# A change to a kernel

A Trainium2 kernel in raw Bass. Each change is traced through the code before it is run; then its result is given, and at the end why.

## The inputs

From the reference program:

~~~python
D_MODEL = 1024
BATCH = 1
SEQ = 2048
DEPTH = 1
CHUNK = 64
Q_BLOCK = 128
N_MEM = 256
EPS = 1e-6
ROPE_THETA = 500000.0
SB_HEADS = 8
SB_HEAD_DIM = D_MODEL // 16
SB_WIDTH = SB_HEADS * SB_HEAD_DIM
DF_HEADS = 4
DF_QK_DIM = D_MODEL // 32
DF_V_DIM = 2 * DF_QK_DIM
DF_WIDTH = DF_HEADS * DF_V_DIM
DF_ROT_DIMS = DF_QK_DIM // 4
MEM_HEADS = 4
MEM_HEAD_DIM = D_MODEL // 16
MEM_WIDTH = MEM_HEADS * MEM_HEAD_DIM
MIX_WIDTH = SB_WIDTH + DF_WIDTH + MEM_WIDTH
PROJ_SIZES = (SB_WIDTH, SB_WIDTH, SB_WIDTH, SB_WIDTH,
              2 * DF_HEADS * DF_QK_DIM, 2 * DF_HEADS * DF_QK_DIM,
              DF_WIDTH, DF_WIDTH,
              MEM_WIDTH, MEM_WIDTH)
PROJ_WIDTH = sum(PROJ_SIZES)
kernel_name = 'hymba_stickbreak_diffattn_memxattn_block'
_drawn_inputs = setup_inputs
def setup_inputs(seed: int = 0) -> dict:
    key = jax.random.key(seed)
    ks = jax.random.split(key, 12)
    f32 = jnp.float32
    x = jax.random.normal(ks[0], (BATCH, SEQ, D_MODEL), f32)
    mem = jax.random.normal(ks[1], (BATCH, N_MEM, D_MODEL), f32)
    offset = jax.random.randint(ks[2], (BATCH, 1), 0, 4096, dtype=jnp.int32)
    positions = (offset + jnp.arange(SEQ, dtype=jnp.int32)[None, :]).astype(jnp.int32)
    w_in = jax.random.normal(ks[3], (DEPTH, D_MODEL, PROJ_WIDTH), f32) * D_MODEL ** -0.5
    w_mem_kv = jax.random.normal(ks[4], (DEPTH, D_MODEL, 2 * MEM_WIDTH), f32) * D_MODEL ** -0.5
    w_out = jax.random.normal(ks[5], (DEPTH, MIX_WIDTH, D_MODEL), f32) * MIX_WIDTH ** -0.5
    g_pre = 1.0 + 0.02 * jax.random.normal(ks[6], (DEPTH, D_MODEL), f32)
    g_post = 1.0 + 0.02 * jax.random.normal(ks[7], (DEPTH, D_MODEL), f32)
    g_mem = 1.0 + 0.02 * jax.random.normal(ks[8], (DEPTH, D_MODEL), f32)
    g_subln = 1.0 + 0.02 * jax.random.normal(ks[9], (DEPTH, DF_V_DIM), f32)
    df_lambda = 0.1 * jax.random.normal(ks[10], (DEPTH, 4, DF_QK_DIM), f32)
    return {'x': x, 'mem': mem, 'positions': positions, 'w_in': w_in, 'w_mem_kv': w_mem_kv,
            'w_out': w_out, 'g_pre': g_pre, 'g_post': g_post, 'g_mem': g_mem,
            'g_subln': g_subln, 'df_lambda': df_lambda}
def setup_inputs(seed=0):
    import zlib
    import numpy as np
    out = dict(_drawn_inputs(seed))
    spreads = {}
    factors = {'g_post': 4.056, 'g_mem': 8.0, 'g_subln': 5.688, 'df_lambda': 4.744}
    for name, (base, spread) in spreads.items():
        noise = np.random.default_rng([zlib.crc32(name.encode()), seed]).standard_normal(out[name].shape)
        drawn = base * np.exp(spread * noise) if base else spread * noise
        out[name] = __import__('jax').numpy.asarray(drawn.astype(out[name].dtype))
    for name, factor in factors.items():
        out[name] = (out[name] * factor).astype(out[name].dtype)
    return out
~~~

## The kernel

This version passes the check below. Parts that the changes do not touch are left out, as marked.

~~~python
from contextlib import ExitStack
import math
import numpy as np
import concourse.bass as bass
from concourse import mybir
F32 = mybir.dt.float32
F32R = mybir.dt.float32r
BF16 = mybir.dt.bfloat16
I32 = mybir.dt.int32
ACT = mybir.ActivationFunctionType
ALU = mybir.AluOpType
AXX = mybir.AxisListType.X
P = 128
D = 1024
S = 2048
DC = D // P
SB = S // P
TQ = 512
NT = S // TQ
NMEM = 256
EPS = 1e-6
HD = 64
SB_H, DF_H, M_H = 8, 4, 4
DQ = 32
V_W = (SB_H + DF_H) * HD
WIDE, NARROW = 256, 128
N_V, N_G = V_W // WIDE, D // WIDE
C_SB = N_V + N_G
C_MK = C_SB + SB_H
C_M = C_MK + 4
C_DF = C_M + M_H // 2
NEG = -1e30
Z_MAX = 44.0
THETA = 500000.0
LAMBDA_INIT = 0.8 - 0.6 * math.exp(-0.3 * 0)
SB_STEPS = [(t, kb, max(0, kb - 4 * t)) for t in range(NT) for kb in range(4 * t + 4)]
N_ST = len(SB_STEPS)
SB_LAST = {t: max(i for i, s in enumerate(SB_STEPS) if s[0] == t) for t in range(NT)}
Z_BANK = (0, 1, 2, 3, 6)
PJ_BANK = (7, 6, 7, 7)
SB_PROJECT = ((1, 3), (2, 5), (3, 14))
SB_SPLIT = SB_PROJECT[-1][1] + 4
SB_MULS = [i for i, s in enumerate(SB_STEPS) if s[1] > 0]
DF_STEPS = [(t, kb, max(0, kb - 4 * t), m) for t in range(NT) for kb in range(4 * t + 4) for m in range(2)]
N_DF = len(DF_STEPS)
DF_UNITS = []
# ... lines 47 to 50 left out
N_UN = len(DF_UNITS)
def df_unit_range(t):
    idx = [u for u, x in enumerate(DF_UNITS) if x[1] == t]
    return idx[0], idx[-1] + 1
def df_order(final):
    out = [("u", u) for u in range(*df_unit_range(0))]
    step = 0
# ... lines 58 to 76 left out
DF_ORDER = {final: df_order(final) for final in (False, True)}
def build(nc, x, mem, positions, w_wide, w_narrow, w_out, g_pre, g_post, g_mem, g_subln,
          df_lambda, const_sq, const_col, out):
    ctx = ExitStack()
    with ctx:
        def sb(name, shape, dt, stack=ctx):
            return stack.enter_context(nc.sbuf_tensor(name, shape, dt))
        def sem(name):
            return ctx.enter_context(nc.semaphore(name))
        def dram(name, shape):
            return nc.dram_tensor(name, shape, F32, kind="Internal").ap()
# ... lines 88 to 104 left out
        ring = sb("ring", [P, 6, TQ], F32)
        v1 = sb("v1", [P, SB, HD + 1], F32)
        acc = sb("acc", [P, 2, 4, HD], F32)
        ps = ctx.enter_context(nc.psum_tensor("ps", [P, 8, 512], F32))
# ... lines 109 to 122 left out
                sb_s = sb("sb_s", [P, S], F32R, a)
                sb_ma = sb("sb_ma", [P, S], F32R, a)
                sb_mb = sb("sb_mb", [P, S], F32R, a)
                sp_hi = sb("sp_hi", [P, 2, TQ], F32R, a)
                sp_lo = sb("sp_lo", [P, 2, TQ], F32R, a)
# ... lines 128 to 154 left out
        def w_hi(cols, dc):
            return w_hl[:, dc * cols:(dc + 1) * cols]
        def w_lo(cols, dc):
            return w_hl[:, (DC + dc) * cols:(DC + dc + 1) * cols]
        def raw(cols, dc):
            return w_raw[:, dc * cols:(dc + 1) * cols]
# ... lines 161 to 164 left out
        def col(k, u, n=1):
            return small[:, 8 + 8 * k + 4 * u:8 + 8 * k + 4 * u + n]
# ... lines 167 to 173 left out
        pos_in, trig_ch, trig_val, trig_out = sem("pos_in"), sem("trig_ch"), sem("trig_val"), sem("trig_out")
        sp_ps, sp_act, sp_dve = sem("sp_ps"), sem("sp_act"), sem("sp_dve")
        sb_z, sb_e, sb_ln, sb_sp, sb_hi, sb_lo, sb_cum, sb_w, sb_o, sb_acc, sb_ch = (
            sem("sb_" + n) for n in ("z", "e", "ln", "sp", "hi", "lo", "cum", "w", "o", "acc", "ch"))
        sb_zero = sem("sb_zero")
        sb_v, sb_yout = sem("sb_v"), [sem("sb_yout0"), sem("sb_yout1")]
        mm_in, mm_sq, mm_ch, mm_ln, mm_y0, mm_h, mm_ps, mm_hi, mm_lo, mm_kv, mm_ka, mm_kd = (
            sem("mm_" + n) for n in ("in", "sq", "ch", "ln", "y0", "h", "ps", "hi", "lo", "kv", "ka", "kd"))
        m_pj, m_qhi, m_qlo = sem("m_pj"), sem("m_qhi"), sem("m_qlo")
# ... lines 183 to 201 left out
        v_rows = v_scr.rearrange("h (b p) d -> h p b d", p=P)
        w_raw_n = w_raw[:, 0:DC * NARROW]
        @block.sync
        def _(sp):
# ... lines 206 to 212 left out
            def load_x(t, u):
                sp.dma_start(xb[:, u, :], x[bass.ts(t, P), :]).then_inc(x_in[u], 16)
# ... lines 215 to 241 left out
            with sp.Fori(0, N_G - 1) as c:
                sp.wait_ge(w_lo_ok, c * DC + (N_V + 1) * DC)
                sp.dma_start(w_raw[:], w_wide[c + (N_V + 1)]).then_inc(w_raw_in, 16)
                store_gates(c)
            sp.wait_ge(w_lo_ok, C_SB * DC)
            sp.dma_start(w_raw_n, w_narrow[0]).then_inc(w_raw_in, 16)
            sp.wait_ge(trig_val, 2)
            sp.dma_start(rot_scr[0], turns[:]).then_inc(trig_out, 16)
            sp.dma_start(rot_scr[1], trig[:]).then_inc(trig_out, 16)
            store_gates(N_G - 1)
            for q in range(2):
                sp.wait_ge(vg_out[q], 1 + 32 * 4 * (N_V + N_G))
            sp.wait_ge(trig_out, 32)
            with sp.Fori(0, SB_H) as h:
                sp.wait_ge(sb_o, 1 + h * N_ST)
                sp.dma_start(v1[:, :, 0:HD], v_rows[h]).then_inc(sb_v, 16)
                sp.wait_ge(w_lo_ok, h * DC + (C_SB + 1) * DC)
                sp.dma_start(w_raw_n, w_narrow[h + 1]).then_inc(w_raw_in, 16)
                for t in range(NT):
                    sp.wait_ge(sb_acc, 1 + h * N_ST + (SB_LAST[t] + 1))
                    sp.dma_start(y_rows[t][:, :, bass.ts(h, HD)], acc[:, t % 2]).then_inc(sb_yout[t % 2], 16)
            sp.wait_ge(sb_acc, 1 + SB_H * N_ST)
            sp.dma_start(mem_g, g_mem.broadcast_to((P, D))).then_inc(mm_in, 16)
            sp.dma_start(mem_x, mem[0:P, :]).then_inc(mm_in, 16)
            sp.wait_ge(mm_h, 1)
            sp.dma_start(mem_x, mem[P:2 * P, :]).then_inc(mm_in, 16)
            for c in range(C_MK, C_M):
                sp.wait_ge(w_lo_ok, (c + 1) * DC)
                sp.dma_start(w_raw_n, w_narrow[c + 1 - C_SB]).then_inc(w_raw_in, 16)
            for p in range(2):
                sp.wait_ge(w_lo_ok, (C_M + p + 1) * DC)
                sp.dma_start(w_raw_n, w_narrow[C_M + p + 1 - C_SB]).then_inc(w_raw_in, 16)
                for qb in range(SB):
                    sp.wait_ge(m_y, p * SB + qb + 1)
                    c0 = (SB_H + DF_H + 2 * p) * HD
                    sp.dma_start(y_scr[qb * P:(qb + 1) * P, c0:c0 + 2 * HD].rearrange("p (a d) -> p a d", a=2),
                                 acc[:, qb % 2, 0:2, :]).then_inc(m_yout[qb % 2], 16)
            def differential(h, final):
                for n in range(NT):
                    sp.wait_ge(df_t1, 1 + h * NT + n)
                    sp.wait_ge(df_t2, 1 + h * NT + n)
                    sp.dma_start(w_raw[:, DC * NARROW:].rearrange("p (q s) -> p q s", q=2)[:, 0, :],
                                 rot_scr[0, :, n * TQ:(n + 1) * TQ]).then_inc(df_cs, 16)
                    sp.dma_start(w_raw[:, DC * NARROW:].rearrange("p (q s) -> p q s", q=2)[:, 1, :],
                                 rot_scr[1, :, n * TQ:(n + 1) * TQ]).then_inc(df_cs, 16)
                    if n == 0:
                        sp.wait_ge(df_o, 1 + h * N_DF)
                        sp.dma_start(v1[:, :, 0:HD], v_rows[h + SB_H]).then_inc(df_v, 16)
                if not final:
                    sp.wait_ge(w_lo_ok, h * DC + (C_DF + 1) * DC)
                    sp.dma_start(w_raw_n, w_narrow[h + (C_DF + 1 - C_SB)]).then_inc(w_raw_in, 16)
                for t in range(NT):
                    sp.wait_ge(df_yok, h * NT + (t + 1))
                    sp.dma_start(y_rows[t][:, :, bass.ds(h * HD + SB_H * HD, HD)], acc[:, t % 2]).then_inc(df_yout[t % 2], 16)
# ... lines 296 to 302 left out
            def load_y(t, u):
                sp.dma_start(yb[:, u, :], y_scr[bass.ts(t, P), :]).then_inc(o_in[u], 16)
                sp.dma_start(gb[:, u, :], gate_scr[bass.ts(t, P), :]).then_inc(o_in[u], 16)
            def load_xr(t, u):
                sp.dma_start(xr[:, u, :], x[bass.ts(t, P), :]).then_inc(o_xr[u], 16)
            def store(t, u):
                sp.wait_ge(o_fin, t + 1)
                sp.dma_start(out[bass.ts(t, P), :], ob[:, u, :]).then_inc(o_out[u], 16)
# ... lines 311 to 325 left out
        def _(pe):
# ... lines 327 to 353 left out
                            if b == 7 and r == 1 and dc < DC - 1:
                                mm.then_inc(w_free, 1)
                    mm.then_inc(vg_ps, 1)
            def project(c, n, bank, done):
                for dc in range(DC):
                    if n == 0:
                        pe.wait_ge(w_lo_ok, c * DC + (dc + 1))
                    cols = slice(n * TQ, (n + 1) * TQ)
                    pe.matmul(ps[:, bank, :], w_hi(NARROW, dc), ht_hi[:, dc, cols], start=(dc == 0), stop=False)
                    pe.matmul(ps[:, bank, :], w_hi(NARROW, dc), ht_lo[:, dc, cols], start=False, stop=False)
                    mm = pe.matmul(ps[:, bank, :], w_lo(NARROW, dc), ht_hi[:, dc, cols], start=False, stop=(dc == DC - 1))
                    if n == NT - 1 and dc < DC - 1:
                        mm.then_inc(w_free, 1)
                mm.then_inc(done, 1)
            def sb_scores(h, i):
                t, kb, j0 = SB_STEPS[i]
                if kb == 0:
                    pe.wait_ge(sp_act, h * 12 + 3 * (t + 1))
                    pe.wait_ge(sp_dve, h * 8 + 2 * (t + 1))
                if i >= 5:
                    pe.wait_ge(sb_w, h * N_ST + (i - 4))
                z = ps[:, Z_BANK[i % 5], j0 * P:TQ]
                cols = slice(t * TQ + j0 * P, (t + 1) * TQ)
                diag = kb >= 4 * t
                pe.matmul(z, sb_s[:, kb * P:(kb + 1) * P], sb_ma[:, cols], start=True, stop=False)
                mm = pe.matmul(z, sb_s[:, kb * P:(kb + 1) * P], sb_mb[:, cols], start=False, stop=True)
                if diag:
                    mm = pe.matmul(ps[:, Z_BANK[i % 5], j0 * P:(j0 + 1) * P], ident_b[:], sb_mask[:], start=False, stop=True,
                                   skip_group_check=True)
                mm.then_inc(sb_z, 1)
            def sb_sums(h, i):
                j0 = SB_STEPS[i][2]
                pe.wait_ge(sb_lo, h * N_ST + (i + 1))
                for part in (sp_hi, sp_lo):
                    mm = pe.matmul(ps[:, Z_BANK[i % 5], j0 * P:TQ], negtri[:], part[:, i % 2, j0 * P:TQ], start=False, stop=True,
                                   skip_group_check=True)
                mm.then_inc(sb_cum, 1)
            def sb_values(h, i):
                t, kb, j0 = SB_STEPS[i]
                if i == 0:
                    pe.wait_ge(sb_v, h * 16 + 16)
                pe.wait_ge(sb_acc, 1 + h * N_ST + max(0, i - 1))
                pe.wait_ge(sb_w, h * N_ST + (i + 1))
                for j in range(j0, 4):
                    mm = pe.matmul(ps[:, 4 + i % 2, j * (HD + 1):(j + 1) * (HD + 1)], ring[:, 3 + i % 2, j * P:(j + 1) * P],
                                   v1[:, kb, :], start=True, stop=True)
                mm.then_inc(sb_o, 1)
            pe.wait_ge(vg_ok, 8 * (N_V + N_G + 1))
            def stick(h, final):
                for i in range(N_ST + 4):
                    for n, at in SB_PROJECT:
                        if i == at:
                            if n >= 2:
                                pe.wait_ge(sp_act, h * 12 + 3 * (1 if n == 2 else 3))
                                pe.wait_ge(sp_dve, h * 8 + 2 * (1 if n == 2 else 3))
                            project(h + C_SB, n, PJ_BANK[n], sp_ps)
                    if i == N_ST and not final:
                        project(h + (C_SB + 1), 0, PJ_BANK[0], sp_ps)
                    if i < N_ST:
                        sb_scores(h, i)
                    if 3 <= i < N_ST + 3:
                        sb_sums(h, i - 3)
                    if i >= 4:
                        sb_values(h, i - 4)
            project(C_SB, 0, PJ_BANK[0], sp_ps)
            pe.wait_ge(sb_zero, 1)
            with pe.Fori(0, SB_H - 1) as h:
                stick(h, False)
            stick(SB_H - 1, True)
            for b in range(2):
                pe.wait_ge(mm_h, b + 1)
                for dc in range(DC):
# ... lines 426 to 534 left out
            def differential(h, final):
                for n in range(NT + 1):
                    if n < NT:
                        if n < 2:
                            pe.wait_ge(df_mx, 1 + h * N_UN)
                        else:
                            pe.wait_ge(df_x, h * NT + (n - 1))
                        project(h + C_DF, n, 2 + n % 2, df_pj)
                    if n >= 1:
                        k = n - 1
                        if k >= 2:
                            pe.wait_ge(df_t2, 1 + h * NT + (k - 1))
                        pe.wait_ge(df_x, h * NT + (k + 1))
                        pe.matmul(ps[:, k % 2, :], rotperm[:], ring[:, k % 2, :], start=True, stop=True).then_inc(df_px, 1)
                pe.wait_ge(df_rows0, h * 2 + 2)
                for what, k in DF_ORDER[final]:
                    if what == "u":
                        df_unit(h, k)
                    if what == "s":
                        df_scores(h, k)
                    if what == "p":
                        df_values(h, k)
# ... lines 557 to 595 left out
        def _(act):
            act.preload_act_table_set("natural_log_exp_and_others")
            def split_hi(c, cols, dc, free, whole=False):
                if dc == 0:
                    act.wait_ge(w_raw_in, c * 16 + 16)
                if free is not None:
                    done, value = free
                    if dc < DC - 1 and not whole:
                        act.wait_ge(w_free, c * (DC - 1) + (dc + 1 - (DC - 1)))
                    else:
                        act.wait_ge(done, value)
                nc.scalar.activation(w_hi(cols, dc), raw(cols, dc), ACT.Copy).then_inc(w_hi_ok, 1)
            def rsqrt_of(var, ln, y0, var_ok, n, ln_ok, y0_ok):
                act.wait_ge(var_ok, n)
                nc.scalar.activation(ln, var, ACT.Ln).then_inc(ln_ok, 1)
                act.wait_ge(ln_ok, n)
                nc.scalar.activation(y0, ln, ACT.Exp, scale=-0.5).then_inc(y0_ok, 1)
            def norm_square(t, u):
                act.wait_ge(x_in[u], (t - u) * 8 + 16)
                act.wait_ge(ht_ps, 1 + t - 1) if not isinstance(t, int) or t >= 2 else None
                nc.scalar.activation(hb[:, u, :], xb[:, u, :], ACT.Square, accum_out=col(0, u)).then_inc(x_sq, 1)
            def norm_hi(t, u):
                act.wait_ge(ht_ps, 1 + t + 1)
                for g in range(2):
                    nc.scalar.activation(ht_hi[:, 4 * g:4 * g + 4, bass.ts(t, P)],
                                         ps[:, 2 * u + g, :].rearrange("p (c s) -> p c s", c=4), ACT.Copy).then_inc(ht_hi_ok, 1)
# ... lines 622 to 646 left out
            def vg_last(c):
                return (vg_ps, c * 8)
            with act.Fori(0, N_V) as c:
                for b in range(8):
# ... lines 651 to 654 left out
                    act.wait_ge(vg_ps, c * 8 + (b + 1))
                    nc.scalar.activation(ring[:, b % 2, :], ps[:, b, :], ACT.Copy).then_inc(vg_ok, 1)
            def gates(c, cols):
                for b in range(8):
                    if b == 7:
                        for dc in range(DC):
                            split_hi(c + (N_V + 1), cols, dc, (vg_ps, c * 8 + (N_V * 8 + 8)), whole=cols == NARROW)
                    act.wait_ge(vg_ok, c * 8 + (N_V * 8 + 8 + b - 1))
                    act.wait_ge(vg_ps, c * 8 + (N_V * 8 + b + 1))
                    nc.scalar.activation(ring[:, 2 + b % 2, :], ps[:, b, :], ACT.Exp, scale=-1.0).then_inc(vg_e, 1)
            with act.Fori(0, N_G - 1) as c:
                gates(c, WIDE)
            gates(N_G - 1, NARROW)
            def sb_exp_z(h, i):
                j0 = SB_STEPS[i][2]
                if i >= 3:
                    act.wait_ge(sb_lo, h * N_ST + (i - 2))
                act.wait_ge(sb_z, h * N_ST + (i + 1))
                nc.scalar.activation(ring[:, i % 3, j0 * P:], ps[:, Z_BANK[i % 5], j0 * P:], ACT.Exp).then_inc(sb_e, 1)
            def sb_log(h, i):
                j0 = SB_STEPS[i][2]
                act.wait_ge(sb_e, h * N_ST + (i + 1))
                nc.scalar.activation(ring[:, i % 3, j0 * P:], ring[:, i % 3, j0 * P:], ACT.Ln, bias=1.0).then_inc(sb_ln, 1)
            def sb_exp_w(h, i):
                j0 = SB_STEPS[i][2]
                if i >= 2:
                    act.wait_ge(sb_o, 1 + h * N_ST + (i - 1))
                act.wait_ge(sb_cum, h * N_ST + (i + 1))
                nc.scalar.activation(ring[:, 3 + i % 2, j0 * P:], ps[:, Z_BANK[i % 5], j0 * P:], ACT.Exp).then_inc(sb_w, 1)
            act.wait_ge(trig_out, 32)
            for q in range(2):
                act.wait_ge(vg_out[q], 1 + 32 * 4 * (N_V + N_G))
            def sb_stack_hi(h, n, k):
                cols, bank = slice(n * TQ, (n + 1) * TQ), PJ_BANK[n]
                act.wait_ge(sp_ps, h * NT + (n + 1))
                if k == 0:
                    nc.scalar.activation(sb_ma[0:HD, cols], ps[0:HD, bank, :], ACT.Copy, scale=HD ** -0.5).then_inc(sp_act, 1)
                if k == 1:
                    nc.scalar.activation(sb_s[HD:P, cols], ps[HD:P, bank, :], ACT.Copy).then_inc(sp_act, 1)
                if k == 2:
                    nc.scalar.activation(sb_ma[HD:P, cols], ps[0:HD, bank, :], ACT.Copy, scale=HD ** -0.5).then_inc(sp_act, 1)
            def stick(h, final):
                for i in range(N_ST + 3):
                    if i == SB_PROJECT[0][1]:
                        for k in range(3):
                            sb_stack_hi(h, 1, k)
                    if 1 <= i <= N_ST:
                        sb_log(h, i - 1)
                    if i < N_ST:
                        sb_exp_z(h, i)
                    if i >= 3:
                        sb_exp_w(h, i - 3)
                    for n, at in SB_PROJECT[1:]:
                        if at <= i < at + 3:
                            sb_stack_hi(h, n, i - at)
                    if i == N_ST and not final:
                        for k in range(3):
                            sb_stack_hi(h + 1, 0, k)
                    if SB_SPLIT <= i < SB_SPLIT + DC:
                        split_hi(h + (C_SB + 1), NARROW, i - SB_SPLIT, (sp_ps, h * NT + NT))
            for k in range(3):
                sb_stack_hi(0, 0, k)
            with act.Fori(0, SB_H - 1) as h:
                stick(h, False)
            stick(SB_H - 1, True)
            for b in range(2):
                act.wait_ge(mm_in, 32 + 16 * b)
                if b:
# ... lines 723 to 725 left out
                if b:
                    act.wait_ge(mm_ch, 6)
                    nc.scalar.activation(col(2, 1), col(1, 1), ACT.Ln).then_inc(mm_ln, 1)
                    act.wait_ge(mm_ln, 2)
                    nc.scalar.activation(col(3, 1), col(2, 1), ACT.Exp, scale=-0.5).then_inc(mm_y0, 1)
                act.wait_ge(mm_ps, b + 1)
                for g in range(2):
                    nc.scalar.activation(mt_hi[:, 4 * g:4 * g + 4, b * P:(b + 1) * P],
                                         ps[:, g, :].rearrange("p (c s) -> p c s", c=4), ACT.Copy).then_inc(mm_hi, 1)
            for k in range(4):
                for dc in range(DC):
                    split_hi(C_MK + k + 1, NARROW, dc, (mm_kv, k + 1))
                act.wait_ge(mm_kv, k + 1)
                if k < 2:
                    nc.scalar.activation(km_hi[:, k, :], ps[:, 2 + k, 0:NMEM], ACT.Copy).then_inc(mm_ka, 1)
                else:
                    nc.scalar.activation(vm[:, :, (k - 2) * P:(k - 1) * P], ps[:, 2 * k:2 * k + 2, 0:P], ACT.Copy).then_inc(mm_ka, 1)
            for p in range(2):
                for n in range(NT):
# ... lines 745 to 774 left out
            def df_exp(h, i):
                j0 = DF_STEPS[i][2]
                act.wait_ge(df_o, 1 + h * N_DF + max(0, i - 2))
                act.wait_ge(df_z, h * N_DF + (i + 1))
                nc.scalar.activation(ring[:, i % 3, j0 * P:], ps[:, i % 2, j0 * P:], ACT.Exp, scale=DQ ** -0.5).then_inc(df_e, 1)
            def differential(h, final):
                for n in range(NT + 1):
                    if n < NT:
                        if n >= 2:
                            act.wait_ge(df_t1, 1 + h * NT + (n - 1))
                            act.wait_ge(df_px, h * NT + (n - 1))
                        act.wait_ge(df_pj, h * NT + (n + 1))
                        nc.scalar.activation(ring[:, n % 2, :], ps[:, 2 + n % 2, :], ACT.Copy).then_inc(df_x, 1)
                    if n >= 1:
                        df_place_hi(h, n - 1)
                for what, k in DF_ORDER[final]:
                    if what == "s":
                        df_exp(h, k)
                        if not final and 8 <= k < 8 + DC:
                            split_hi(h + (C_DF + 1), NARROW, k - 8, (df_pj, h * NT + NT))
                    if what == "l":
                        rsqrt_of(col(4, 0, 4), col(5, 0, 4), col(6, 0, 4), df_var, h * NT + (k + 1), df_ln, df_y0)
                    if what == "w":
                        act.wait_ge(wo_in[k % 2], 16 * (k // 2 + 1))
                        nc.scalar.activation(wo_hi[:, k, :], w_raw[:, (k % 2) * D:(k % 2 + 1) * D], ACT.Copy).then_inc(wo_hi_ok, 1)
# ... lines 800 to 831 left out
        def _(dve):
            def split_lo(c, cols, dc):
                dve.wait_ge(w_hi_ok, c * DC + (dc + 1))
                nc.vector.tensor_tensor(w_lo(cols, dc), raw(cols, dc), w_hi(cols, dc).bitcast(F32), ALU.subtract).then_inc(w_lo_ok, 1)
# ... lines 836 to 855 left out
            def norm_var(t, u):
                dve.wait_ge(x_sq, t + 1)
                nc.vector.tensor_scalar(col(1, u), col(0, u), 1.0 / D, EPS, ALU.mult, ALU.add).then_inc(x_var, 1)
            def norm_rows(t, u):
                dve.wait_ge(x_y0, t + 1)
                newton(col(1, u), col(3, u), col(4, u), col(5, u), x_nr, t * 4)
                nc.vector.scalar_tensor_tensor(out=hb[:, u, :], in0=xb[:, u, :], scalar=col(5, u), in1=gpre_b[:],
                                               op0=ALU.mult, op1=ALU.mult).then_inc(h_rows, 1)
# ... lines 864 to 913 left out
            def gates(c, cols):
                for b in range(8):
                    if b == 7:
                        for dc in range(DC):
                            split_lo(c + (N_V + 1), cols, dc)
                    e = ring[:, 2 + b % 2, :]
                    dve.wait_ge(vg_e, c * 8 + (b + 1))
                    nc.vector.tensor_scalar(e, e, 1.0, None, ALU.add).then_inc(vg_ch, 1)
                    dve.wait_ge(vg_ch, c * 16 + (2 * b + 1))
                    nc.vector.reciprocal(e, e).then_inc(vg_ch, 1)
                    dve.wait_ge(vg_out[b % 2], 1 + c * 128 + (128 * N_V + 32 * (b // 2)))
                    dve.wait_ge(vg_ch, c * 16 + (2 * b + 2))
                    nc.vector.tensor_tensor(ring[:, b % 2, :], ps[:, b, :], e, ALU.mult).then_inc(vg_ok, 1)
            with dve.Fori(0, N_G - 1) as c:
                gates(c, WIDE)
            gates(N_G - 1, NARROW)
            def sb_softplus(h, i):
                j0 = SB_STEPS[i][2]
                dve.wait_ge(sb_ln, h * N_ST + (i + 1))
                sp_ = ring[:, i % 3, j0 * P:]
                nc.vector.scalar_tensor_tensor(out=sp_, in0=sp_, scalar=Z_MAX, in1=ps[:, Z_BANK[i % 5], j0 * P:],
                                               op0=ALU.min, op1=ALU.max).then_inc(sb_sp, 1)
                if i >= 2:
                    dve.wait_ge(sb_cum, h * N_ST + (i - 1))
                dve.wait_ge(sb_sp, h * N_ST + (i + 1))
                nc.vector.tensor_copy(sp_hi[:, i % 2, j0 * P:], sp_).then_inc(sb_hi, 1)
            def sb_add(h, i):
                t, kb, j0 = SB_STEPS[i]
                o = ps[:, 4 + i % 2, 0:4 * (HD + 1)].rearrange("p (j d) -> p j d", j=4)[:, j0:, :]
                a = acc[:, t % 2, j0:, :]
                dve.wait_ge(sb_o, 1 + h * N_ST + (i + 1))
                if kb == 0:
                    dve.wait_ge(sb_yout[t % 2], 1 + h * 32 + (16 if t >= 2 else 0))
                    nc.vector.tensor_copy(a, o[:, :, 0:HD]).then_inc(sb_acc, 1)
                    return
                dve.wait_ge(sb_acc, 1 + h * N_ST + i)
                nc.vector.scalar_tensor_tensor(out=a, in0=o[:, :, HD:HD + 1].broadcast_to((P, 4 - j0, HD)), scalar=-1.0, in1=a,
                                               op0=ALU.add, op1=ALU.mult).then_inc(sb_ch, 1)
                dve.wait_ge(sb_ch, h * len(SB_MULS) + (5 + SB_MULS.index(i)))
                nc.vector.tensor_tensor(a, o[:, :, 0:HD], a, ALU.subtract).then_inc(sb_acc, 1)
            def sb_stack_lo(h, n, k):
                cols, bank = slice(n * TQ, (n + 1) * TQ), PJ_BANK[n]
                dve.wait_ge(sp_act, h * 12 + (3 * n + 3))
                if k == 0:
                    nc.vector.scalar_tensor_tensor(out=sb_mb[HD:P, cols], in0=ps[0:HD, bank, :], scalar=HD ** -0.5,
                                                   in1=sb_ma[0:HD, cols].bitcast(F32), op0=ALU.mult, op1=ALU.subtract).then_inc(sp_dve, 1)
                if k == 1:
                    nc.vector.tensor_tensor(sb_s[0:HD, cols], ps[HD:P, bank, :], sb_s[HD:P, cols].bitcast(F32),
                                            ALU.subtract).then_inc(sp_dve, 1)
            def stick(h, final):
                for i in range(N_ST + 5):
                    if i == SB_PROJECT[0][1] + 1:
                        for k in range(2):
                            sb_stack_lo(h, 1, k)
                    if i >= 5:
                        sb_add(h, i - 5)
                    if 1 <= i <= N_ST:
                        sb_softplus(h, i - 1)
                    for n, at in SB_PROJECT[1:]:
                        if at + 3 <= i < at + 5:
                            sb_stack_lo(h, n, i - at - 3)
                    if i == N_ST and not final:
                        for k in range(2):
                            sb_stack_lo(h + 1, 0, k)
                    if SB_SPLIT < i <= SB_SPLIT + DC:
                        split_lo(h + (C_SB + 1), NARROW, i - SB_SPLIT - 1)
            nc.vector.memset(sb_mb[0:HD, :].bitcast(F32), 0.0).then_inc(sb_zero, 1)
            for k in range(2):
                sb_stack_lo(0, 0, k)
            with dve.Fori(0, SB_H - 1) as h:
                stick(h, False)
            stick(SB_H - 1, True)
            for b in range(2):
                dve.wait_ge(mm_sq, b + 1)
                nc.vector.tensor_scalar(col(1, b), col(0, b), 1.0 / D, EPS, ALU.mult, ALU.add).then_inc(mm_ch, 1)
# ... lines 989 to 1087 left out
            def differential(h, final):
                for n in range(NT + 1):
                    if n < NT:
                        dve.wait_ge(df_x, h * NT + (n + 1))
                        if n == 0:
                            dve.wait_ge(df_cs, h * 128 + 32)
                            nc.vector.tensor_tensor(ring[:, 2, :], ring[:, 0, :], cos_c, ALU.mult).then_inc(df_t1, 1)
                            for m in range(2):
                                nc.vector.memset(df_m[m][96:P, :].bitcast(F32), 0.0).then_inc(df_rows0, 1)
                    if n >= 1:
                        df_rotate(h, n - 1)
                        if n < NT:
                            dve.wait_ge(df_cs, h * 128 + 32 * (n + 1))
                            nc.vector.tensor_tensor(ring[:, 2 + n % 2, :], ring[:, n % 2, :], cos_c, ALU.mult).then_inc(df_t1, 1)
                dve.wait_ge(df_lo, h * NT + NT)
                for what, k in DF_ORDER[final]:
                    if what == "u":
                        df_unit(h, k)
                    if what == "s" and not final and 9 <= k < 9 + DC:
                        split_lo(h + (C_DF + 1), NARROW, k - 9)
                    if what == "f":
                        df_end(h, k)
                    if what == "g":
                        df_norm(h, k)
                    if what == "w":
                        dve.wait_ge(wo_hi_ok, k + 1)
                        nc.vector.tensor_tensor(wo_lo[:, k, :], w_raw[:, (k % 2) * D:(k % 2 + 1) * D], wo_hi[:, k, :].bitcast(F32),
                                                ALU.subtract).then_inc(wo_lo_ok, 1)
# ... lines 1116 to 1125 left out
            def out_gate(t, u, value):
                dve.wait_ge(o_in[u], value)
                nc.vector.tensor_tensor(yb[:, u, :], yb[:, u, :], gb[:, u, :], ALU.mult).then_inc(o_yg, 1)
            def out_lo(t, u):
                for g in range(2):
                    dve.wait_ge(o_thi, t * 2 + (g + 1))
                    nc.vector.tensor_tensor(yt_lo[:, u, 4 * g:4 * g + 4, :], ps[:, 2 * u + g, :].rearrange("p (c s) -> p c s", c=4),
                                            yt_hi[:, u, 4 * g:4 * g + 4, :].bitcast(F32), ALU.subtract).then_inc(o_tlo, 1)
# ... lines 1134 to 1166 left out
        def _(pool):
            with pool.Fori(0, SB_H) as h:
                for i in range(N_ST):
                    j0 = SB_STEPS[i][2]
                    pool.wait_ge(sb_hi, h * N_ST + (i + 1))
                    pool.sem_inc(pool_go, 1)
                    nc.gpsimd.tensor_tensor(sp_lo[:, i % 2, j0 * P:], ring[:, i % 3, j0 * P:],
                                            sp_hi[:, i % 2, j0 * P:].bitcast(F32), ALU.subtract).then_inc(sb_lo, 1)
            def differential(h):
                for n in range(NT):
                    cols = slice(n * TQ, (n + 1) * TQ)
                    pool.wait_ge(df_lo, h * NT + (n + 1))
                    for m in range(2):
                        for k, (dst, q0, src) in enumerate(((df_s, DQ, 2 * DQ + m * DQ), (df_m, 2 * DQ, m * DQ))):
                            pool.wait_ge(df_pl_p, 1 + h * 16 + (4 * n + 2 * m + k))
                            pool.sem_inc(pool_go, 1)
                            nc.gpsimd.tensor_scalar(dst[m][q0:q0 + DQ, cols], lo_tmp[src:src + DQ, n % 2, :].bitcast(F32),
                                                    1.0, 0.0, ALU.mult, ALU.add).then_inc(df_pl_p, 1)
            with pool.Fori(0, DF_H) as h:
                differential(h)
            pool.wait_ge(df_t2, 1 + DF_H * NT)
            pool.wait_ge(w_lo_ok, (C_DF + DF_H) * DC)
            for dc in range(DC):
                if dc >= 2:
                    pool.wait_ge(wo_lo_ok, dc - 1)
                nc.gpsimd.dma_start(w_raw[:, (dc % 2) * D:(dc % 2 + 1) * D], w_out[dc * P:(dc + 1) * P, :]).then_inc(wo_in[dc % 2], 16)
def kernel(x, mem, positions, w_in, w_mem_kv, w_out, g_pre, g_post, g_mem, g_subln, df_lambda):
    import concourse.bacc as bacc
    from concourse.bass_utils import run_bass_kernel_spmd
    def tiled(cols):
        return np.ascontiguousarray(cols.reshape(DC, P, -1).transpose(1, 0, 2).reshape(P, -1))
# ... lines 1198 to 1200 left out
    part, at = {}, 0
    for name, n in zip(names, sizes):
        part[name] = w[:, at:at + n]
# ... lines 1204 to 1207 left out
    def head(q, k, h):
        return np.concatenate([part[q][:, h * HD:(h + 1) * HD], part[k][:, h * HD:(h + 1) * HD]], axis=1)
# ... lines 1210 to 1238 left out
    args = [nc.dram_tensor(n, a.shape, mybir.dt.from_np(a.dtype), kind="ExternalInput").ap() for n, a in arrays.items()]
    args.append(nc.dram_tensor("out_y", (S, D), F32, kind="ExternalOutput").ap())
# ... lines 1241 to 1244 left out
~~~

## The check

Each version is built for the chip and then run in the instruction-level simulator with its race detector on. The run must end, and the outputs must be finite and agree with the reference within bounds. A version can fail by a data race, a semaphore race, a deadlock, NaN or inf, wrong values, a read of memory that it has not written, or a refusal by the build. The simulator fills memory that was never written with NaN and refuses most reads of bytes that still belong to an earlier tile. The race detector takes semaphore waits and drains, with what follows from them, as order. Queue order serves between TensorE's matmuls and transposes, except in the row-tile case below; on another engine it does not order a compute instruction's write after an earlier compute instruction's read, whatever the distance. It also counts as data races, when nothing orders them, two engines on one PSUM bank and 32-partition quadrant, reads included; two matmuls from different row tiles of one tiling mode into one bank and quadrant; and two Pool instructions in which different Q7 cores both read or both write the same 16 partitions, the cores being counted from each operand's start partition. A wait on an engine's compute instruction covers its earlier compute instructions. Most reads of SBUF or PSUM bytes last written under another tensor's name are refused, padding included.

## Change 1, to the kernel above

~~~diff
--- before.py
+++ after.py
@@ -37,9 +37,9 @@
 N_ST = len(SB_STEPS)
 SB_LAST = {t: max(i for i, s in enumerate(SB_STEPS) if s[0] == t) for t in range(NT)}
 Z_BANK = (0, 1, 2, 3, 6)
-PJ_BANK = (7, 6, 7, 7)
-SB_PROJECT = ((1, 3), (2, 5), (3, 14))
-SB_SPLIT = SB_PROJECT[-1][1] + 4
+SB_LEAD = 5
+SB_PROJECT = ((0, 2, 5), (0, 3, 12), (1, 0, 27), (1, 1, 34))
+SB_SPLIT = 18
 SB_MULS = [i for i, s in enumerate(SB_STEPS) if s[1] > 0]
 DF_STEPS = [(t, kb, max(0, kb - 4 * t), m) for t in range(NT) for kb in range(4 * t + 4) for m in range(2)]
 N_DF = len(DF_STEPS)
@@ -176,7 +176,7 @@
         sb_z, sb_e, sb_ln, sb_sp, sb_hi, sb_lo, sb_cum, sb_w, sb_o, sb_acc, sb_ch = (
             sem("sb_" + n) for n in ("z", "e", "ln", "sp", "hi", "lo", "cum", "w", "o", "acc", "ch"))
         sb_zero = sem("sb_zero")
-        sb_v, sb_yout = sem("sb_v"), [sem("sb_yout0"), sem("sb_yout1")]
+        sb_v, sb_yout = [sem("sb_v0"), sem("sb_v1")], [sem("sb_yout0"), sem("sb_yout1")]
         mm_in, mm_sq, mm_ch, mm_ln, mm_y0, mm_h, mm_ps, mm_hi, mm_lo, mm_kv, mm_ka, mm_kd = (
             sem("mm_" + n) for n in ("in", "sq", "ch", "ln", "y0", "h", "ps", "hi", "lo", "kv", "ka", "kd"))
         m_pj, m_qhi, m_qlo = sem("m_pj"), sem("m_qhi"), sem("m_qlo")
@@ -252,14 +252,24 @@
             for q in range(2):
                 sp.wait_ge(vg_out[q], 1 + 32 * 4 * (N_V + N_G))
             sp.wait_ge(trig_out, 32)
-            with sp.Fori(0, SB_H) as h:
-                sp.wait_ge(sb_o, 1 + h * N_ST)
-                sp.dma_start(v1[:, :, 0:HD], v_rows[h]).then_inc(sb_v, 16)
+            def load_v(h, first, end):
+                sp.dma_start(v1[:, first:end, 0:HD], v_rows[h][:, first:end, :]).then_inc(sb_v[first > 0], 16)
+            def stick(h, more):
                 sp.wait_ge(w_lo_ok, h * DC + (C_SB + 1) * DC)
                 sp.dma_start(w_raw_n, w_narrow[h + 1]).then_inc(w_raw_in, 16)
                 for t in range(NT):
+                    if t == NT - 1 and more:
+                        sp.wait_ge(sb_o, h * N_ST + (1 + SB_STEPS.index((NT - 1, 4, 0))))
+                        load_v(h + 1, 0, 4)
+                        sp.wait_ge(sb_o, h * N_ST + (1 + N_ST))
+                        load_v(h + 1, 4, SB)
                     sp.wait_ge(sb_acc, 1 + h * N_ST + (SB_LAST[t] + 1))
                     sp.dma_start(y_rows[t][:, :, bass.ts(h, HD)], acc[:, t % 2]).then_inc(sb_yout[t % 2], 16)
+            load_v(0, 0, 4)
+            load_v(0, 4, SB)
+            with sp.Fori(0, SB_H - 1) as h:
+                stick(h, True)
+            stick(SB_H - 1, False)
             sp.wait_ge(sb_acc, 1 + SB_H * N_ST)
             sp.dma_start(mem_g, g_mem.broadcast_to((P, D))).then_inc(mm_in, 16)
             sp.dma_start(mem_x, mem[0:P, :]).then_inc(mm_in, 16)
@@ -354,8 +364,8 @@
                             if b == 7 and r == 1 and dc < DC - 1:
                                 mm.then_inc(w_free, 1)
                     mm.then_inc(vg_ps, 1)
-            def project(c, n, bank, done):
-                for dc in range(DC):
+            def project(c, n, bank, done, part=None):
+                for dc in range(DC) if part is None else range(2 * part, 2 * part + 2):
                     if n == 0:
                         pe.wait_ge(w_lo_ok, c * DC + (dc + 1))
                     cols = slice(n * TQ, (n + 1) * TQ)
@@ -364,12 +374,14 @@
                     mm = pe.matmul(ps[:, bank, :], w_lo(NARROW, dc), ht_hi[:, dc, cols], start=False, stop=(dc == DC - 1))
                     if n == NT - 1 and dc < DC - 1:
                         mm.then_inc(w_free, 1)
-                mm.then_inc(done, 1)
+                if part in (None, 3):
+                    mm.then_inc(done, 1)
             def sb_scores(h, i):
-                t, kb, j0 = SB_STEPS[i]
+                t, kb, j0 = SB_STEPS[i % N_ST]
                 if kb == 0:
-                    pe.wait_ge(sp_act, h * 12 + 3 * (t + 1))
-                    pe.wait_ge(sp_dve, h * 8 + 2 * (t + 1))
+                    n = i // N_ST * NT + t + 1
+                    pe.wait_ge(sp_act, h * 12 + 3 * n)
+                    pe.wait_ge(sp_dve, h * 8 + 2 * n)
                 if i >= 5:
                     pe.wait_ge(sb_w, h * N_ST + (i - 4))
                 z = ps[:, Z_BANK[i % 5], j0 * P:TQ]
@@ -382,44 +394,52 @@
                                    skip_group_check=True)
                 mm.then_inc(sb_z, 1)
             def sb_sums(h, i):
-                j0 = SB_STEPS[i][2]
+                j0 = SB_STEPS[i % N_ST][2]
                 pe.wait_ge(sb_lo, h * N_ST + (i + 1))
                 for part in (sp_hi, sp_lo):
                     mm = pe.matmul(ps[:, Z_BANK[i % 5], j0 * P:TQ], negtri[:], part[:, i % 2, j0 * P:TQ], start=False, stop=True,
                                    skip_group_check=True)
                 mm.then_inc(sb_cum, 1)
             def sb_values(h, i):
-                t, kb, j0 = SB_STEPS[i]
-                if i == 0:
-                    pe.wait_ge(sb_v, h * 16 + 16)
+                t, kb, j0 = SB_STEPS[i % N_ST]
+                if i % N_ST == 0:
+                    pe.wait_ge(sb_v[0], h * 16 + (16 * (i // N_ST) + 16))
+                if i == SB_STEPS.index((1, 4, 0)):
+                    pe.wait_ge(sb_v[1], h * 16 + 16)
                 pe.wait_ge(sb_acc, 1 + h * N_ST + max(0, i - 1))
                 pe.wait_ge(sb_w, h * N_ST + (i + 1))
                 for j in range(j0, 4):
-                    mm = pe.matmul(ps[:, 4 + i % 2, j * (HD + 1):(j + 1) * (HD + 1)], ring[:, 3 + i % 2, j * P:(j + 1) * P],
+                    mm = pe.matmul(ps[:, 4 + i % 2, j * (HD + 1):(j + 1) * (HD + 1)], ring[:, 4 + i % 2, j * P:(j + 1) * P],
                                    v1[:, kb, :], start=True, stop=True)
                 mm.then_inc(sb_o, 1)
             pe.wait_ge(vg_ok, 8 * (N_V + N_G + 1))
-            def stick(h, final):
-                for i in range(N_ST + 4):
-                    for n, at in SB_PROJECT:
+            def sb_slot(h, i, more):
+                for ahead, n, at in SB_PROJECT:
+                    if at <= i < at + 4 and (more or not ahead):
                         if i == at:
-                            if n >= 2:
-                                pe.wait_ge(sp_act, h * 12 + 3 * (1 if n == 2 else 3))
-                                pe.wait_ge(sp_dve, h * 8 + 2 * (1 if n == 2 else 3))
-                            project(h + C_SB, n, PJ_BANK[n], sp_ps)
-                    if i == N_ST and not final:
-                        project(h + (C_SB + 1), 0, PJ_BANK[0], sp_ps)
-                    if i < N_ST:
-                        sb_scores(h, i)
-                    if 3 <= i < N_ST + 3:
-                        sb_sums(h, i - 3)
-                    if i >= 4:
-                        sb_values(h, i - 4)
-            project(C_SB, 0, PJ_BANK[0], sp_ps)
+                            k = ahead * NT + n
+                            pe.wait_ge(sp_act, h * 12 + 3 * k)
+                            pe.wait_ge(sp_dve, h * 8 + 2 * k)
+                        project(h + (C_SB + ahead), n, 7, sp_ps, i - at)
+                if more or i < N_ST:
+                    sb_scores(h, i)
+                if 3 <= i and (more or i < N_ST + 3):
+                    sb_sums(h, i - 3)
+                if 4 <= i and (more or i < N_ST + 4):
+                    sb_values(h, i - 4)
+            for n in range(2):
+                if n:
+                    pe.wait_ge(sp_act, 3)
+                    pe.wait_ge(sp_dve, 2)
+                project(C_SB, n, 7, sp_ps)
             pe.wait_ge(sb_zero, 1)
+            for i in range(SB_LEAD):
+                sb_slot(0, i, True)
             with pe.Fori(0, SB_H - 1) as h:
-                stick(h, False)
-            stick(SB_H - 1, True)
+                for i in range(SB_LEAD, SB_LEAD + N_ST):
+                    sb_slot(h, i, True)
+            for i in range(SB_LEAD, SB_LEAD + N_ST):
+                sb_slot(SB_H - 1, i, False)
             for b in range(2):
                 pe.wait_ge(mm_h, b + 1)
                 for dc in range(DC):
@@ -666,57 +686,53 @@
                 gates(c, WIDE)
             gates(N_G - 1, NARROW)
             def sb_exp_z(h, i):
-                j0 = SB_STEPS[i][2]
-                if i >= 3:
-                    act.wait_ge(sb_lo, h * N_ST + (i - 2))
+                j0 = SB_STEPS[i % N_ST][2]
+                if i >= 4:
+                    act.wait_ge(sb_lo, h * N_ST + (i - 3))
                 act.wait_ge(sb_z, h * N_ST + (i + 1))
-                nc.scalar.activation(ring[:, i % 3, j0 * P:], ps[:, Z_BANK[i % 5], j0 * P:], ACT.Exp).then_inc(sb_e, 1)
+                nc.scalar.activation(ring[:, i % 4, j0 * P:], ps[:, Z_BANK[i % 5], j0 * P:], ACT.Exp).then_inc(sb_e, 1)
             def sb_log(h, i):
-                j0 = SB_STEPS[i][2]
+                j0 = SB_STEPS[i % N_ST][2]
                 act.wait_ge(sb_e, h * N_ST + (i + 1))
-                nc.scalar.activation(ring[:, i % 3, j0 * P:], ring[:, i % 3, j0 * P:], ACT.Ln, bias=1.0).then_inc(sb_ln, 1)
+                nc.scalar.activation(ring[:, i % 4, j0 * P:], ring[:, i % 4, j0 * P:], ACT.Ln, bias=1.0).then_inc(sb_ln, 1)
             def sb_exp_w(h, i):
-                j0 = SB_STEPS[i][2]
+                j0 = SB_STEPS[i % N_ST][2]
                 if i >= 2:
                     act.wait_ge(sb_o, 1 + h * N_ST + (i - 1))
                 act.wait_ge(sb_cum, h * N_ST + (i + 1))
-                nc.scalar.activation(ring[:, 3 + i % 2, j0 * P:], ps[:, Z_BANK[i % 5], j0 * P:], ACT.Exp).then_inc(sb_w, 1)
+                nc.scalar.activation(ring[:, 4 + i % 2, j0 * P:], ps[:, Z_BANK[i % 5], j0 * P:], ACT.Exp).then_inc(sb_w, 1)
+            def sb_stack_hi(h, n, k):
+                cols = slice(n % NT * TQ, (n % NT + 1) * TQ)
+                act.wait_ge(sp_ps, h * NT + (n + 1))
+                dst, src, scale = ((sb_ma[0:HD, cols], ps[0:HD, 7, :], HD ** -0.5), (sb_s[HD:P, cols], ps[HD:P, 7, :], 1.0),
+                                   (sb_ma[HD:P, cols], ps[0:HD, 7, :], HD ** -0.5))[k]
+                nc.scalar.activation(dst, src, ACT.Copy, scale=scale).then_inc(sp_act, 1)
+            def sb_slot(h, i, more):
+                if 1 <= i and (more or i <= N_ST):
+                    sb_log(h, i - 1)
+                if more or i < N_ST:
+                    sb_exp_z(h, i)
+                if 3 <= i and (more or i < N_ST + 3):
+                    sb_exp_w(h, i - 3)
+                for ahead, n, at in SB_PROJECT:
+                    if at + 4 <= i < at + 6 and (more or not ahead):
+                        for k in (0, 1) if i == at + 4 else (2,):
+                            sb_stack_hi(h, ahead * NT + n, k)
+                if SB_SPLIT <= i < SB_SPLIT + DC:
+                    split_hi(h + (C_SB + 1), NARROW, i - SB_SPLIT, (sp_ps, h * NT + NT))
             act.wait_ge(trig_out, 32)
             for q in range(2):
                 act.wait_ge(vg_out[q], 1 + 32 * 4 * (N_V + N_G))
-            def sb_stack_hi(h, n, k):
-                cols, bank = slice(n * TQ, (n + 1) * TQ), PJ_BANK[n]
-                act.wait_ge(sp_ps, h * NT + (n + 1))
-                if k == 0:
-                    nc.scalar.activation(sb_ma[0:HD, cols], ps[0:HD, bank, :], ACT.Copy, scale=HD ** -0.5).then_inc(sp_act, 1)
-                if k == 1:
-                    nc.scalar.activation(sb_s[HD:P, cols], ps[HD:P, bank, :], ACT.Copy).then_inc(sp_act, 1)
-                if k == 2:
-                    nc.scalar.activation(sb_ma[HD:P, cols], ps[0:HD, bank, :], ACT.Copy, scale=HD ** -0.5).then_inc(sp_act, 1)
-            def stick(h, final):
-                for i in range(N_ST + 3):
-                    if i == SB_PROJECT[0][1]:
-                        for k in range(3):
-                            sb_stack_hi(h, 1, k)
-                    if 1 <= i <= N_ST:
-                        sb_log(h, i - 1)
-                    if i < N_ST:
-                        sb_exp_z(h, i)
-                    if i >= 3:
-                        sb_exp_w(h, i - 3)
-                    for n, at in SB_PROJECT[1:]:
-                        if at <= i < at + 3:
-                            sb_stack_hi(h, n, i - at)
-                    if i == N_ST and not final:
-                        for k in range(3):
-                            sb_stack_hi(h + 1, 0, k)
-                    if SB_SPLIT <= i < SB_SPLIT + DC:
-                        split_hi(h + (C_SB + 1), NARROW, i - SB_SPLIT, (sp_ps, h * NT + NT))
-            for k in range(3):
-                sb_stack_hi(0, 0, k)
+            for n in range(2):
+                for k in range(3):
+                    sb_stack_hi(0, n, k)
+            for i in range(SB_LEAD):
+                sb_slot(0, i, True)
             with act.Fori(0, SB_H - 1) as h:
-                stick(h, False)
-            stick(SB_H - 1, True)
+                for i in range(SB_LEAD, SB_LEAD + N_ST):
+                    sb_slot(h, i, True)
+            for i in range(SB_LEAD, SB_LEAD + N_ST):
+                sb_slot(SB_H - 1, i, False)
             for b in range(2):
                 act.wait_ge(mm_in, 32 + 16 * b)
                 if b:
@@ -928,9 +944,9 @@
                 gates(c, WIDE)
             gates(N_G - 1, NARROW)
             def sb_softplus(h, i):
-                j0 = SB_STEPS[i][2]
+                j0 = SB_STEPS[i % N_ST][2]
                 dve.wait_ge(sb_ln, h * N_ST + (i + 1))
-                sp_ = ring[:, i % 3, j0 * P:]
+                sp_ = ring[:, i % 4, j0 * P:]
                 nc.vector.scalar_tensor_tensor(out=sp_, in0=sp_, scalar=Z_MAX, in1=ps[:, Z_BANK[i % 5], j0 * P:],
                                                op0=ALU.min, op1=ALU.max).then_inc(sb_sp, 1)
                 if i >= 2:
@@ -952,37 +968,36 @@
                 dve.wait_ge(sb_ch, h * len(SB_MULS) + (5 + SB_MULS.index(i)))
                 nc.vector.tensor_tensor(a, o[:, :, 0:HD], a, ALU.subtract).then_inc(sb_acc, 1)
             def sb_stack_lo(h, n, k):
-                cols, bank = slice(n * TQ, (n + 1) * TQ), PJ_BANK[n]
+                cols = slice(n % NT * TQ, (n % NT + 1) * TQ)
                 dve.wait_ge(sp_act, h * 12 + (3 * n + 3))
                 if k == 0:
-                    nc.vector.scalar_tensor_tensor(out=sb_mb[HD:P, cols], in0=ps[0:HD, bank, :], scalar=HD ** -0.5,
+                    nc.vector.scalar_tensor_tensor(out=sb_mb[HD:P, cols], in0=ps[0:HD, 7, :], scalar=HD ** -0.5,
                                                    in1=sb_ma[0:HD, cols].bitcast(F32), op0=ALU.mult, op1=ALU.subtract).then_inc(sp_dve, 1)
                 if k == 1:
-                    nc.vector.tensor_tensor(sb_s[0:HD, cols], ps[HD:P, bank, :], sb_s[HD:P, cols].bitcast(F32),
+                    nc.vector.tensor_tensor(sb_s[0:HD, cols], ps[HD:P, 7, :], sb_s[HD:P, cols].bitcast(F32),
                                             ALU.subtract).then_inc(sp_dve, 1)
-            def stick(h, final):
-                for i in range(N_ST + 5):
-                    if i == SB_PROJECT[0][1] + 1:
-                        for k in range(2):
-                            sb_stack_lo(h, 1, k)
-                    if i >= 5:
-                        sb_add(h, i - 5)
-                    if 1 <= i <= N_ST:
-                        sb_softplus(h, i - 1)
-                    for n, at in SB_PROJECT[1:]:
-                        if at + 3 <= i < at + 5:
-                            sb_stack_lo(h, n, i - at - 3)
-                    if i == N_ST and not final:
-                        for k in range(2):
-                            sb_stack_lo(h + 1, 0, k)
-                    if SB_SPLIT < i <= SB_SPLIT + DC:
-                        split_lo(h + (C_SB + 1), NARROW, i - SB_SPLIT - 1)
+            def sb_slot(h, i, more):
+                if i >= 5:
+                    sb_add(h, i - 5)
+                if 1 <= i and (more or i <= N_ST):
+                    sb_softplus(h, i - 1)
+                for ahead, n, at in SB_PROJECT:
+                    if at + 5 <= i < at + 7 and (more or not ahead):
+                        sb_stack_lo(h, ahead * NT + n, i - at - 5)
+                if SB_SPLIT < i <= SB_SPLIT + DC:
+                    split_lo(h + (C_SB + 1), NARROW, i - SB_SPLIT - 1)
+            dve.wait_ge(trig_out, 32)
             nc.vector.memset(sb_mb[0:HD, :].bitcast(F32), 0.0).then_inc(sb_zero, 1)
-            for k in range(2):
-                sb_stack_lo(0, 0, k)
+            for n in range(2):
+                for k in range(2):
+                    sb_stack_lo(0, n, k)
+            for i in range(SB_LEAD):
+                sb_slot(0, i, True)
             with dve.Fori(0, SB_H - 1) as h:
-                stick(h, False)
-            stick(SB_H - 1, True)
+                for i in range(SB_LEAD, SB_LEAD + N_ST):
+                    sb_slot(h, i, True)
+            for i in range(SB_LEAD, SB_LEAD + N_ST):
+                sb_slot(SB_H - 1, i, False)
             for b in range(2):
                 dve.wait_ge(mm_sq, b + 1)
                 nc.vector.tensor_scalar(col(1, b), col(0, b), 1.0 / D, EPS, ALU.mult, ALU.add).then_inc(mm_ch, 1)
@@ -1167,10 +1182,10 @@
         def _(pool):
             with pool.Fori(0, SB_H) as h:
                 for i in range(N_ST):
-                    j0 = SB_STEPS[i][2]
+                    j0 = SB_STEPS[i % N_ST][2]
                     pool.wait_ge(sb_hi, h * N_ST + (i + 1))
                     pool.sem_inc(pool_go, 1)
-                    nc.gpsimd.tensor_tensor(sp_lo[:, i % 2, j0 * P:], ring[:, i % 3, j0 * P:],
+                    nc.gpsimd.tensor_tensor(sp_lo[:, i % 2, j0 * P:], ring[:, i % 4, j0 * P:],
                                             sp_hi[:, i % 2, j0 * P:].bitcast(F32), ALU.subtract).then_inc(sb_lo, 1)
             def differential(h):
                 for n in range(NT):
~~~

### Trace

1. The hunks, in order.
- Constants: `PJ_BANK` goes, `SB_LEAD = 5`, `SB_PROJECT` becomes four (ahead, n, slot) triples, `SB_SPLIT = 18`.
- Semaphores: `sb_v` becomes a pair.
- SP: `v1` is loaded in blocks 0:4 and 4:16, the next head's during t=3.
- PE: `project` gains `part`; head steps run over slots 5..44 with a five-slot lead; weights move to `ring[4..5]`; every projection uses bank 7.
- ACT: `ring` index `i % 4`, `sb_lo` wait `i - 3`, new `sb_stack_hi`, slots.
- DVE: the same indices, a `trig_out` wait, slots.
- Pool: `i % 4`.

2. Do indices stay consistent across heads? `N_ST` = 4+8+12+16 = 40. Producers on PE, ACT and DVE count to i=44, while Pool restarts at 0. 40 is divisible by 4, 5 and 2, so step 40 of head h and step 0 of head h+1 agree on ring slot, `Z_BANK`, `sp_hi` half and weight slot. `ring` has six slots, so 4 and 5 exist.

3. Does slot coverage lose or repeat a step? The lead gives scores 0..4, sums 0..1, values 0, softplus 0..3. The loop body at slots 5..44 gives scores 5..44, sums 2..41, values 1..40, softplus 4..43, adds 0..39. The next body starts at score 5, sum 2, value 1, softplus 4, which are local numbers for 45, 42, 41, 44. The last head stops at score 39, sum 39 (slot 42), value 39 (slot 43), add 39 (slot 44). Each step occurs once.

4. Ring reuse. `exp_z` of i writes slot i%4, last used by step i-4. `act.wait_ge(sb_lo, h * N_ST + (i - 3))` covers steps through i-4. Pool's read is that increment, and it follows DVE's copy through `sb_hi`. Slot 4+i%2: `sb_o` at `1 + h*N_ST + (i-1)` covers values i-2. The first body trip has i=5 for `exp_z` and i=2 for `exp_w`, so neither wait is skipped for later heads. Closed.

5. Z banks and `sp_hi`/`sp_lo`. Scores i reuse the bank of i-5; `sb_w` at i-4 covers `exp_w` of i-5. Body scores start at i=5, so the guard is always present. `sp_hi[i%2]` is rewritten after `sb_cum` at i-1, which covers sums i-2; Pool's `sp_lo` write follows through `sb_hi`. Bank 6 is now only a Z bank, free at first after `pe.wait_ge(vg_ok, ...)`.

6. Bank 7, shared by all projections. At i == at, k = ahead*4+n: PE waits for `sp_act` h*12+3k and `sp_dve` h*8+2k, which is three and two increments for every earlier projection of this numbering. Values for h=0: n=2 waits 6/4, n=3 waits 9/6, next n=0 12/8, next n=1 15/10. The prelude uses 3/2 before n=1. DVE reads bank 7 only after `sp_act` 3n+3, so ACT and DVE do not meet there. The Trainium skill's PSUM page says a start flag clears bits only over its own bank and quadrants, so the score, sum and value matmuls interleaved between the four parts leave bank 7's group alone. Parts cover dc 0..7 in order, with `done` only at part 3.

7. Does stacking the next head early overwrite operands still in use? Next n=0 writes columns 0:512 of `sb_s`, key blocks 0..3, last used by steps 24..27 at t=3. Its `sp_ps` increment is on part 3 at slot 30, after scores 29 on PE. Next n=1 writes blocks 4..7, last used by steps 28..31; its part 3 is at slot 37, after scores 36. The tensor engine page states that matmuls start and complete in program order, so ACT's `sp_ps` wait covers these. Query columns t=0 and t=1 were last used by steps 0..11. n=2 and n=3 are stacked in the next body, after slot 44. DVE's low parts follow `sp_act`.

8. Are operands ready? Scores 40 wait n=5: `sp_act` h*12+15, `sp_dve` h*8+10, met by DVE slots 32 and 33. Scores 44 (t=1) wait n=6: 18/12, met at DVE slots 39 and 40. Scores 12 need n=3: 9/6, DVE slots 10 and 11. Scores 24 need 12/8, slots 17 and 18.

9. Weights. Head h's n=3 at slots 12..15 raises `w_free` seven times, as `split_hi` expects, with the eighth behind `sp_ps` h*4+4. Splits run at ACT 18..25 and DVE 19..26; PE's next n=0 starts at 27 with `w_lo_ok` waits. SP refills `w_raw_n` only after the previous split. The last head still splits the first memory weight. Counts agree.

10. `v1`. `SB_STEPS.index((3, 4, 0))` = 28, so SP waits h*40+29. The base of `sb_o` is 1, so values through 27 are done: the last readers of blocks 0..3. Blocks 4..15 wait for h*40+41, all 40 values. PE: values 0 need `sb_v[0]` 16, values 40 need h*16+32, values 8 need `sb_v[1]` h*16+16. Each count is one whole DMA of 16 on that semaphore, and the next on it starts only after PE passed the earlier wait. Column 64 is untouched by both loads.

11. The removed `sp.wait_ge(sb_o, 1 + h * N_ST)` at h=0: did it order the ones column before PE? The initial write is in left-out lines. Pool's printed body begins with its loop and holds no such write. An early DVE write would be covered by `pe.wait_ge(sb_zero, 1)`, an ACT one by `sb_w`. SP's load still follows `vg_out`, hence DVE's gate work and the `v_scr` stores. No printed line shows a gap.

12. Can a cycle form? In the prelude PE n=1 waits for ACT's three and DVE's two; DVE first waits for `trig_out`, sent by SP before the last gate stores, from values already made. PE slot 12 needs DVE slot 11, which needs ACT slot 11, which needs PE slot 11. PE slot 44 needs SP's first `v1` load, which needs values 27 and the t=2 store. SP's second load needs values 39 at PE slot 43, before the `sb_v` wait in slot 44. Add 0 of the next head needs `sb_yout[0]` 1+32(h+1), the t=0 and t=2 stores. All point backwards.

13. The value banks 4 and 5 alternate; `sb_acc` at `1 + h*N_ST + i - 1` covers add i-2, also at i=40 (39). The memory phase starts after `sb_acc` 1+320, which covers the new ring slots through the chain of waits. `SB_MULS` indexing is used only for 0..39.

14. Weighing: no fault is established. The riskiest new access is the early stacking of the next head into `sb_s` during t=3; the `sp_ps` increment on part 3, issued after the last reading scores, closes it. The remaining doubt is the unseen initial increment of `sb_o` and other left-out lines. The forecast is a pass.

Verdict before the run: it passes the check (chance of passing: 84 in 100).

### Result

The version passed the check.

## Why change 1 passed

A near version failed with a semaphore race:

~~~text
SemaphoreRace: PE (I-1303) waits for semaphore $142 sb_v >= 16, which can be met by SP (I-390) (incremented it to 16) and also by SP (I-391) (incremented it to 32): on hardware the wait may pass after either.
~~~

From that version to this one:

~~~diff
--- before.py
+++ after.py
@@ -177,5 +177,5 @@
             sem("sb_" + n) for n in ("z", "e", "ln", "sp", "hi", "lo", "cum", "w", "o", "acc", "ch"))
         sb_zero = sem("sb_zero")
-        sb_v, sb_yout = sem("sb_v"), [sem("sb_yout0"), sem("sb_yout1")]
+        sb_v, sb_yout = [sem("sb_v0"), sem("sb_v1")], [sem("sb_yout0"), sem("sb_yout1")]
         mm_in, mm_sq, mm_ch, mm_ln, mm_y0, mm_h, mm_ps, mm_hi, mm_lo, mm_kv, mm_ka, mm_kd = (
             sem("mm_" + n) for n in ("in", "sq", "ch", "ln", "y0", "h", "ps", "hi", "lo", "kv", "ka", "kd"))
@@ -254,5 +254,5 @@
             sp.wait_ge(trig_out, 32)
             def load_v(h, first, end):
-                sp.dma_start(v1[:, first:end, 0:HD], v_rows[h][:, first:end, :]).then_inc(sb_v, 16)
+                sp.dma_start(v1[:, first:end, 0:HD], v_rows[h][:, first:end, :]).then_inc(sb_v[first > 0], 16)
             def stick(h, more):
                 sp.wait_ge(w_lo_ok, h * DC + (C_SB + 1) * DC)
@@ -404,7 +404,7 @@
                 t, kb, j0 = SB_STEPS[i % N_ST]
                 if i % N_ST == 0:
-                    pe.wait_ge(sb_v, h * 32 + (32 * (i // N_ST) + 16))
+                    pe.wait_ge(sb_v[0], h * 16 + (16 * (i // N_ST) + 16))
                 if i == SB_STEPS.index((1, 4, 0)):
-                    pe.wait_ge(sb_v, h * 32 + 32)
+                    pe.wait_ge(sb_v[1], h * 16 + 16)
                 pe.wait_ge(sb_acc, 1 + h * N_ST + max(0, i - 1))
                 pe.wait_ge(sb_w, h * N_ST + (i + 1))
~~~

The easiest place to break was the split `v1` load. `load_v(0, 0, 4)` and `load_v(0, 4, SB)` are issued back to back with no wait between them. `then_inc(sb_v[first > 0], 16)` gives each block its own semaphore, so `sb_v[0] >= 16` can only mean blocks 0..3 of head 0, and `sb_v[1] >= 16` only blocks 4..15.

The near version put both loads on one `sb_v`. Its message says PE's wait `sb_v >= 16` can be met by SP I-390 or SP I-391; these are likely the two starting loads. The rule comes from the message, and the DMA skill page gives the chip side: two DMAs in flight on one semaphore can fill a count together before the first has landed.

Later heads stay ordered. The next load on `sb_v[0]` waits for `sb_o` at h\*40+29, after value 0 passed its wait. The next on `sb_v[1]` waits for h\*40+41, after value 8 passed its own. The same two waits protect the bytes: values 0..27 have finished with blocks 0..3, and all 40 values with blocks 4..15. The old kernel issued one load per head behind a `sb_o` wait, so one semaphore sufficed there.

The trace in hindsight. The forecast was right. Step 10 decided it: "Each count is one whole DMA of 16 on that semaphore" is the property that the near version lacked, though step 14 ranked the `sb_s` stacking as riskier.

Step 12 is loose in one link: "which needs ACT slot 11, which needs PE slot 11". Of ACT slot 11, DVE slot 11 needs only `sb_log` of 10, which opens that slot and waits for nothing of PE slot 11. DVE slot 11 does need PE slot 11, but directly: `sb_softplus` of 10 waits for `sb_cum` at h\*40+9, so for sums 8, issued in PE slot 11. That is before PE slot 12, so the conclusion stands.

Step 11 rested on left-out lines for the ones column. The pass settles that doubt, and the one on the initial `sb_o` count, for the checker.

To carry over. When one DMA load is split into two that are in flight together and waited for separately, check that each has its own semaphore, and that the next load on that semaphore is issued only after the earlier wait has passed or after the increments that the wait counts.
